# A change to a kernel

A Trainium2 kernel in raw Bass. Each change is traced through the code before it is run; then its result is given, and at the end why.

## The inputs

From the reference program:

~~~python
D_MODEL = 1024
BATCH = 1
SEQ = 512
DEPTH = 1
D_A = D_MODEL
CONV_A_WIDTH = 3
D_R = (D_MODEL * 5) // 4
N_RG_BLOCKS = 10
RG_BLOCK = D_R // N_RG_BLOCKS
CONV_R_WIDTH = 4
RG_C = 8.0
SPLITS = (D_A, 2 * D_A, 3 * D_A, 3 * D_A + D_R, 3 * D_A + 2 * D_R, 3 * D_A + 2 * D_R + D_MODEL)
D_IN = 3 * D_A + 2 * D_R + 2 * D_MODEL
N_EXPERTS = 16
N_GROUPS = 4
EXPERTS_PER_GROUP = N_EXPERTS // N_GROUPS
TOP_K = 2
D_FF_EXPERT = D_MODEL // 2
DN_ALPHA = (2.0 * DEPTH) ** 0.25
DN_BETA = (8.0 * DEPTH) ** -0.25
LN_EPS = 1e-5
kernel_name = 'hybrid_conv_rglru_grouped_moe_deepnorm'
_drawn_inputs = setup_inputs
def setup_inputs(seed: int = 0) -> dict:
    key = jax.random.key(seed)
    ks = jax.random.split(key, 24)
    def nrm(k, shape, scale):
        return jax.random.normal(k, shape, jnp.float32) * scale
    u = jax.random.uniform(ks[10], (DEPTH, D_R), jnp.float32, minval=0.9, maxval=0.999)
    p = u ** (1.0 / RG_C)
    rg_lambda = jnp.log(p) - jnp.log1p(-p)
    return {
        'x': nrm(ks[0], (BATCH, SEQ, D_MODEL), 1.0),
        'w_in': nrm(ks[1], (DEPTH, D_MODEL, D_IN), D_MODEL ** -0.5),
        'conv_a_w': nrm(ks[2], (DEPTH, CONV_A_WIDTH, D_A), CONV_A_WIDTH ** -0.5),
        'w_branch_a': nrm(ks[3], (DEPTH, D_A, D_MODEL), DN_BETA * D_A ** -0.5),
        'conv_r_w': nrm(ks[4], (DEPTH, CONV_R_WIDTH, D_R), CONV_R_WIDTH ** -0.5),
        'conv_r_b': nrm(ks[5], (DEPTH, D_R), 0.01),
        'w_rg_a': nrm(ks[6], (DEPTH, N_RG_BLOCKS, RG_BLOCK, RG_BLOCK), RG_BLOCK ** -0.5),
        'b_rg_a': nrm(ks[7], (DEPTH, N_RG_BLOCKS, RG_BLOCK), 0.01),
        'w_rg_x': nrm(ks[8], (DEPTH, N_RG_BLOCKS, RG_BLOCK, RG_BLOCK), RG_BLOCK ** -0.5),
        'b_rg_x': nrm(ks[9], (DEPTH, N_RG_BLOCKS, RG_BLOCK), 0.01),
        'rg_lambda': rg_lambda,
        'w_branch_r': nrm(ks[11], (DEPTH, D_R, D_MODEL), DN_BETA * D_R ** -0.5),
        'w_out': nrm(ks[12], (DEPTH, D_MODEL, D_MODEL), DN_BETA * D_MODEL ** -0.5),
        'ln1_g': 1.0 + nrm(ks[13], (DEPTH, D_MODEL), 0.02),
        'ln1_b': nrm(ks[14], (DEPTH, D_MODEL), 0.02),
        'w_router': nrm(ks[15], (D_MODEL, N_EXPERTS), D_MODEL ** -0.5),
        'b_router': nrm(ks[16], (N_EXPERTS,), 0.01),
        'w_exp_gate': nrm(ks[17], (DEPTH, N_EXPERTS, D_MODEL, D_FF_EXPERT), D_MODEL ** -0.5),
        'w_exp_up': nrm(ks[18], (DEPTH, N_EXPERTS, D_MODEL, D_FF_EXPERT), D_MODEL ** -0.5),
        'w_exp_down': nrm(ks[19], (DEPTH, N_EXPERTS, D_FF_EXPERT, D_MODEL), DN_BETA * D_FF_EXPERT ** -0.5),
        'ln2_g': 1.0 + nrm(ks[20], (DEPTH, D_MODEL), 0.02),
        'ln2_b': nrm(ks[21], (DEPTH, D_MODEL), 0.02),
    }
def setup_inputs(seed=0):
    import zlib
    import numpy as np
    out = dict(_drawn_inputs(seed))
    spreads = {}
    factors = {'b_rg_a': 84.043, 'b_rg_x': 32.393, 'ln2_g': 25.722, 'ln2_b': 23.947, 'conv_r_b': 2.717}
    for name, (base, spread) in spreads.items():
        noise = np.random.default_rng([zlib.crc32(name.encode()), seed]).standard_normal(out[name].shape)
        drawn = base * np.exp(spread * noise) if base else spread * noise
        out[name] = __import__('jax').numpy.asarray(drawn.astype(out[name].dtype))
    for name, factor in factors.items():
        out[name] = (out[name] * factor).astype(out[name].dtype)
    return out
~~~

## The kernel

This version passes the check below. Parts that the changes do not touch are left out, as marked.

~~~python
from contextlib import ExitStack
import concourse.bass as bass
from concourse import mybir
P = 128
F32 = mybir.dt.float32
F32R = mybir.dt.float32r
BF16 = mybir.dt.bfloat16
I32 = mybir.dt.int32
U32 = mybir.dt.uint32
ACT = mybir.ActivationFunctionType
ALU = mybir.AluOpType
AX = mybir.AxisListType.X
# ... lines 13 to 19 left out
        self.eng, self.sem, self.n = eng, sem, 0
    def link(self, ins):
        ins.then_inc(self.sem, 1)
        self.n = self.n + 1
        self.eng.wait_ge(self.sem, self.n)
# ... lines 25 to 30 left out
def trunk_moe(nc, x, w_in, conv_a_w, w_branch_a, conv_r_w, conv_r_b, w_rg_a, b_rg_a, w_rg_x, b_rg_x,
              rg_lambda, w_branch_r, w_out, ln1_g, ln1_b, w_router, b_router,
              w_exp_gate, w_exp_up, w_exp_down, ln2_g, ln2_b, out):
    _, S, D = x.shape
    DR = conv_r_b.shape[1]
    NE, DF = w_exp_gate.shape[1], w_exp_gate.shape[3]
    GRP = 4
    NG = NE // GRP
    KD, KR, KF = D // P, DR // P, DF // P
    TT = S // P
    ALPHA = 2.0 ** 0.25
    BLOCKS = NE + (2 * S - 1) // (P + 1)
    ROWS = 2 * S
    assert (S, D, DR, NE, DF) == (512, 1024, 1280, 16, 512)
    COL_H, COL_B, COL_C = 0, D, 2 * D
# ... lines 46 to 55 left out
    HALVES = 2
    SH = S // HALVES
    CHUNKS = HALVES * KD // 2
# ... lines 59 to 64 left out
    x1d = nc.dram_tensor("x1d", (ROWS + P, D), F32, kind="Internal").ap()
    ys = nc.dram_tensor("ys", (ROWS + P, D), F32, kind="Internal").ap()
    tab = nc.dram_tensor("tab", (BLOCKS * P, 2), I32, kind="Internal").ap()
    with ExitStack() as ctx:
        base = (nc.sbuf_base + 31) // 32 * 32
        def at(name, kib, shape, dt=F32):
            return nc.alloc_sbuf_tensor_at(name, shape, dt, offset=base + int(kib * KIB))
        def sem(name):
            return ctx.enter_context(nc.semaphore(name))
# ... lines 74 to 86 left out
        rows = at("rows", 102, [P, P])
# ... lines 88 to 100 left out
        x1 = at("x1", 186, [P, TT, D])
        ident = at("ident", 202, [P, P])
        before = at("before", 202.5, [P, P])
        ones = at("ones", 203, [P, P])
        chan = at("chan", 203.5, [P, P])
        wr = at("wr", 204, [P, KD, NE])
        decay = at("decay", 204.5, [P, 8, KR])
        brow = at("brow", 204.875, [P, NE])
        iota_e = at("iota_e", 204.9375, [P, NE])
# ... lines 110 to 113 left out
        slots = at("slots", 206.25, [P, P], BF16)
# ... lines 115 to 117 left out
        plan = at("plan", 205.25, [P, 8], I32)
        pick0 = at("pick0", 204.84375, [P, 4], U32)
        cur = at("cur", 205.28125, [P, 2], I32)
        keys = at("keys", 205.3125, [P, 3, TT])
        tokid = at("tokid", 205.375, [P, TT, 2], BF16)
# ... lines 123 to 128 left out
        chosen = at("chosen", 155.75, [P, 2, TT, NE])
# ... lines 130 to 160 stand in the diff
        small_landed = sem("small_landed")
        masks = sem("masks")
# ... lines 163 to 208 left out
        o_l = sem("o_l")
        o_done = sem("o_done")
        ln1_landed = sem("ln1_landed")
# ... lines 212 to 217 stand in the diff
        logit_done = sem("logit_done")
# ... lines 219 to 223 left out
        plan_done = sem("plan_done")
# ... lines 225 to 231 stand in the diff
        scat = sem("scat")
# ... lines 233 to 240 left out
        d_lo = sem("d_lo")
# ... lines 242 to 247 stand in the diff
        silu_done = sem("silu_done")
# ... lines 249 to 260 left out
        C_CA = lambda k, j: k * KD + j
# ... lines 262 to 268 stand in the diff
                if s < 4:
                    sp.wait_ge(gu_lo, b * 4 + (s - 3))
                else:
                    sp.wait_ge(d_lo, b * 2 + (s - 5))
            if expert is not None:
                sp.wait_ge(gu_lo, 4 * NE)
            e = b if expert is None else expert
            w = (w_exp_gate, w_exp_up, w_exp_down)[s // 2]
            w = w[0, e] if isinstance(e, int) else w[0, ds(e, 1)].rearrange("a k n -> (a k) n")
            if s < 4:
                src = w.rearrange("(k p) n -> p k n", p=P)[:, 4 * (s % 2):4 * (s % 2) + 4, :]
            else:
                src = w.rearrange("(k p) n -> p k n", p=P)[:, :, (s - 4) * DF:(s - 3) * DF]
            sp.dma_start(est[s][:], src).then_inc(e_landed[s], 16)
        @block.sync
        def _(sp):
# ... lines 285 to 309 left out
            for src, n in ((conv_a_w[0].rearrange("k (j c) -> (k j) c", c=P), 3 * KD),
# ... lines 311 to 317 stand in the diff
            load_rg(1, 1)
            sp.dma_start(wr[:], w_router.rearrange("(k p) e -> p k e", p=P)).then_inc(small_landed, 16)
            sp.dma_start(brow[:], b_router.rearrange("(a e) -> a e", a=1).to_broadcast([P, NE])
                         ).then_inc(small_landed, 16)
# ... lines 322 to 351 left out
            for s in range(2):
                load_expert(sp, 0, s)
# ... lines 354 to 372 stand in the diff
            with sp.Fori(3, NE) as b:
# ... lines 374 to 399 left out
        def _(pool):
# ... lines 401 to 421 left out
            nc.gpsimd.iota(vacant[:, :, 0], pattern=[[1, P]], base=ROWS,
                           channel_multiplier=0).then_inc(masks, 1)
            nc.gpsimd.memset(vacant[:, :, 1], 0).then_inc(masks, 1)
            pool.wait_ge(masks, 10)
            pool.wait_ge(tile_done, 20)
            pool.dma_start(tab.rearrange("(b p) w -> b p w", p=P), vacant[0:BLOCKS]).then_inc(tab_cleared, 16)
# ... lines 428 to 459 stand in the diff
                if b >= 4:
# ... lines 461 to 463 left out
            pool.wait_ge(plan_done, 2)
# ... lines 465 to 481 left out
        def _(pe):
# ... lines 483 to 508 left out
            pe.wait_ge(xt_lo, 2)
# ... lines 510 to 516 stand in the diff
                for k in range(K):
# ... lines 518 to 521 left out
                    mm = pe.matmul(bank, s_lo[:, k, :], m_hi[:, k, :], start=False, stop=(k == K - 1))
# ... lines 523 to 563 left out
            for N0, bank, moving, read, K in (
# ... lines 565 to 569 left out
                if N0 == N_GA:
# ... lines 571 to 576 stand in the diff
                n = KR if N0 == N_YR else KD
# ... lines 578 to 581 left out
                with pe.Fori(1, n // 2) as i:
# ... lines 583 to 589 stand in the diff
                for k in range(KD):
                    if t == 0:
                        if h == 0:
# ... lines 593 to 642 stand in the diff
                for q in range(t):
# ... lines 644 to 646 left out
            for q in range(TT):
                mm = pe.matmul(psB[1][:, TT * NE:(TT + 1) * NE], ones_b[:], sel[:, q, :],
                               start=(q == 0), stop=(q == TT - 1))
            mm.then_inc(pos_done, 1)
            def rows_t(b, p, landed, count):
                pe.wait_ge(landed, count)
                if not (isinstance(b, int) and b == 0):
                    pe.wait_ge(xe_l, b)
                for k in range(KD):
# ... lines 656 to 672 stand in the diff
                pe.wait_ge(h_done, b + 1)
                if not first:
                    pe.wait_ge(h_l, b)
                for k in range(KF):
                    mm = pe.transpose(psC[1][:, 0, k * P:(k + 1) * P], hb[:, k * P:(k + 1) * P], ident[:])
                mm.then_inc(h_t, 1)
            def down(b, first=False):
                pe.wait_ge(h_l, b + 1)
                for s in range(2):
# ... lines 682 to 684 left out
                    for k in range(KF):
                        pe.matmul(psB[s], hT_hi[:, k, :], ehi[4 + s][:, k, :], start=(k == 0), stop=False)
                        pe.matmul(psB[s], hT_hi[:, k, :], elo[4 + s][:, k, :], start=False, stop=False)
# ... lines 688 to 708 stand in the diff
                gate_up(b)
                rows_t(b + 1, p, landed, count)
                down(b - 1)
# ... lines 712 to 718 stand in the diff
            hidden_t(NE - 1)
            down(NE - 1)
            pe.wait_ge(plan_done, 2)
# ... lines 722 to 742 left out
        def _(act):
# ... lines 744 to 805 left out
            with act.Fori(0, KD // 2) as i:
                for q in range(2):
                    j, m = 2 * i + q, 3 * q
                    N = lambda n: (6 * i + (N_A + m + n), 3 * i + (N_A + m + n) // 2)
# ... lines 810 to 878 left out
            def e_round(b, s, first=False):
                act.wait_ge(e_landed[s], b * 16 + 16)
                if not first:
                    if s < 4:
                        act.wait_ge(gu_used, b * 4 + (s - 3))
                    else:
# ... lines 885 to 893 stand in the diff
# ... lines 894 to 897 left out
            e_round(0, 1, first=True)
# ... lines 899 to 924 stand in the diff
                    act.wait_ge(h_done, b)
                A(sg[:], psA[0], ACT.Silu).then_inc(silu_done, 1)
            def hidden_round(b, first=False):
                act.wait_ge(h_t, b + 1)
                if not first:
                    act.wait_ge(d_used, b * 2)
                A(hT_hi[:], psC[1][:, 0, :].rearrange("p (k c) -> p k c", c=P), ACT.Copy).then_inc(h_h, 1)
            def y_out(b, s):
                act.wait_ge(d_used, b * 2 + (s + 1))
                if b < 2:
                    act.wait_ge(lists_landed, 16)
                else:
# ... lines 937 to 957 stand in the diff
            y_out(NE - 2, 0)
# ... lines 959 to 983 left out
        def _(dve):
# ... lines 985 to 1066 left out
            def gated_conv(i):
                for q in range(2):
                    j, m = 2 * i + q, 3 * q
                    N = 6 * i + (N_A + m)
# ... lines 1071 to 1089 left out
            def branch_a(i):
                for p in range(2):
                    lo(2 * i + (N_BA + p + 2), p)
                    if p == 0:
                        dve.wait_ge(sq_done, i + 1)
                        q = ds(i * QC, QC)
                        chain.link(V.scalar_tensor_tensor(tf[:, q], zf[:, q], 1.0, tf[:, q], ALU.add, ALU.mult))
# ... lines 1097 to 1102 stand in the diff
                    chain.link(V.tensor_tensor_scan(_tile(zbuf, j), _tile(zbuf, j), _tile(ibuf, j), 0.0,
# ... lines 1104 to 1126 left out
            def gr(i, last):
                for p in range(2):
                    lo(2 * i + (N_GR + p + 2), p, K=KR if last else KD)
# ... lines 1130 to 1135 stand in the diff
                h, q = c // (KD // 2), c % (KD // 2)
                dve.wait_ge(o_h, c + 1)
                V.tensor_tensor(o_lo[h][:, 2 * q:2 * q + 2, :], o_st[c % 3][:], o_hi[h][:, 2 * q:2 * q + 2, :],
                                ALU.subtract).then_inc(o_l, 1)
# ... lines 1140 to 1150 left out
            def e_rest(b, s):
                if s < 4:
                    dve.wait_ge(gu_hi, b * 4 + (s + 1))
                else:
                    dve.wait_ge(d_hi, b * 2 + (s - 3))
                V.tensor_tensor(elo[s][:], est[s][:], ehi[s][:], ALU.subtract).then_inc(gu_lo if s < 4 else d_lo, 1)
# ... lines 1157 to 1163 stand in the diff
                chain.link(V.bn_aggr(st1[:, t, 12:14], st1[:, t, 0:12].rearrange("p (a c) -> p a c", c=6)))
                V.tensor_scalar(st1[:, t, 14:15], st1[:, t, 13:14], LN_EPS, 0.25, ALU.add, ALU.mult).then_inc(var_done, 1)
                dve.wait_ge(std_done, t + 1)
                chain.link(V.reciprocal(st1[:, t, 16:17], st1[:, t, 15:16]))
# ... lines 1168 to 1177 stand in the diff
            def variance(u, n, count, eps=LN_EPS):
                dve.wait_ge(stats_done, count)
                for v in range(u, u + n):
                    ins = V.bn_aggr(stat[:, 24 + 2 * v:26 + 2 * v],
# ... lines 1182 to 1211 left out
            dve.wait_ge(ln1_landed, 32)
# ... lines 1213 to 1220 stand in the diff
                chain.link(V.tensor_tensor(o, a, b, op))
            def red(o, a, op):
                chain.link(V.tensor_reduce(o, a, AX, op))
            ex, iota3 = r16[1], iota_e[:].unsqueeze(1).to_broadcast([P, TT, NE])
            lb, inside = r16[2], r16[4]
            def beats(o, v):
                o = o[:].rearrange("p g (a b) -> p g a b", b=4)
                for d, mine, other in ((1, o[:, :, 0:3, 0], o[:, :, 0:3, 3]),
# ... lines 1229 to 1231 left out
                    ins = V.tensor_tensor(other, v[:, :, d:4], v[:, :, 0:4 - d], ALU.is_gt)
# ... lines 1233 to 1241 stand in the diff
            red(r16[3][:].rearrange("p t e -> p (t e)"), won_e[:].rearrange("p g (e c) -> p (g e) c", c=3), ALU.add)
# ... lines 1243 to 1251 left out
            dve.wait_ge(sel_done, 1)
# ... lines 1253 to 1258 stand in the diff
            at_pos = psB[1][:, 0:TT * NE].rearrange("p (t e) -> p t e", e=NE)
# ... lines 1260 to 1281 stand in the diff
            chain.link(V.tensor_tensor_scan(inc, ones[:, 0:NE], ext, 0.0, ALU.mult, ALU.add))
# ... lines 1283 to 1290 left out
            V.tensor_reduce(rowsum[:, 0, :], row[:], AX, ALU.max)
# ... lines 1292 to 1297 stand in the diff
            tt(paid[0][:], r16[8][:], r16[3][:], ALU.mult)
# ... lines 1299 to 1303 left out
            dve.wait_ge(masks, 6)
            for n in range(2):
# ... lines 1306 to 1319 stand in the diff
                V.tensor_tensor(xe_lo[:], psC[0][:].rearrange("p a (k c) -> p (a k) c", c=P), xe_hi[:],
                                ALU.subtract).then_inc(xe_l, 1)
            def hidden(b, first=False):
                dve.wait_ge(silu_done, b + 1)
                dve.wait_ge(gu_used, b * 4 + 4)
                if not first:
                    dve.wait_ge(h_t, b)
                V.tensor_tensor(hb[:], sg[:], psA[1], ALU.mult).then_inc(h_done, 1)
            def hidden_rest(b):
# ... lines 1329 to 1351 stand in the diff
            hidden_rest(NE - 1)
            e_rest(NE - 1, 5)
            dve.wait_ge(plan_done, 2)
# ... lines 1355 to 1408 left out
~~~

## The check

Each version is built for the chip and then run in the instruction-level simulator with its race detector on. The run must end, and the outputs must be finite and agree with the reference within bounds. A version can fail by a data race, a semaphore race, a deadlock, NaN or inf, wrong values, a read of memory that it has not written, or a refusal by the build. The simulator fills memory that was never written with NaN and refuses most reads of bytes that still belong to an earlier tile. The race detector takes semaphore waits and drains, with what follows from them, as order. Queue order serves between TensorE's matmuls and transposes, except in the row-tile case below; on another engine it does not order a compute instruction's write after an earlier compute instruction's read, whatever the distance. It also counts as data races, when nothing orders them, two engines on one PSUM bank and 32-partition quadrant, reads included; two matmuls from different row tiles of one tiling mode into one bank and quadrant; and two Pool instructions in which different Q7 cores both read or both write the same 16 partitions, the cores being counted from each operand's start partition. A wait on an engine's compute instruction covers its earlier compute instructions. Most reads of SBUF or PSUM bytes last written under another tensor's name are refused, padding included.

## Change 1, to the kernel above

~~~diff
--- before.py
+++ after.py
@@ -130,31 +130,37 @@
         rowsum = at("rowsum", 161.75, [P, 2, TT])
         x1T = at("x1T", 170, [P, TT, KD, P])
         ln1_gb = [at("ln1_g", 92, [P, D]), at("ln1_b", 72, [P, D])]
+        wr_b = at("wr_b", 202.5, [P, KD, NE])
+        folded = at("folded", 207.3125, [P, 2, NE])
+        shift = at("shift", 207.4375, [P, TT, NE])
         o_st = [at(f"o_st{p}", 174 + 4 * p, [P, 2, S]) for p in range(3)]
         o_hi = [at(f"o_hi{h}", o, [P, KD, S], F32R) for h, o in enumerate([76, 106])]
         o_lo = [at(f"o_lo{h}", o, [P, KD, S], F32R) for h, o in enumerate([0, 122])]
         st1 = at("st1", 207, [P, TT, 20])
-        est = [at(f"est{s}", o, [P, 4, DF]) for s, o in enumerate([16, 24, 0, 8, 32, 40])]
-        ehi = [at(f"ehi{s}", o, [P, 4, DF], F32R) for s, o in enumerate([48, 64, 76, 106, 122, 170])]
-        elo = [at(f"elo{s}", o, [P, 4, DF], F32R) for s, o in enumerate([56, 96, 84, 114, 130, 178])]
+        est = [at(f"est{s}", o, [P, 4, DF]) for s, o in enumerate([16, 24, 32, 40, 106, 114])]
+        ehi = [at(f"ehi{s}", o, [P, 4, DF], F32R) for s, o in enumerate([48, 64, 76, 0, 122, 170])]
+        elo = [at(f"elo{s}", o, [P, 4, DF], F32R) for s, o in enumerate([56, 96, 84, 8, 130, 178])]
         xe = [at("xe0", 138, [P, D]), at("xe1", 92, [P, D])]
         xe_hi = at("xe_hi", 142, [P, KD, P], F32R)
         xe_lo = at("xe_lo", 146, [P, KD, P], F32R)
+        xe1_hi = at("xe1_hi", 162, [P, KD, P], F32R)
+        xe1_lo = at("xe1_lo", 166, [P, KD, P], F32R)
         sg = at("sg", 150, [P, DF])
         hb = at("hb", 152, [P, DF])
         hT_hi = at("hT_hi", 154, [P, KF, P], F32R)
         hT_lo = at("hT_lo", 156, [P, KF, P], F32R)
         yb = [at("yb0", 158, [P, D]), at("yb1", 72, [P, D])]
         ln2_gb = at("ln2_gb", 162, [P, 2, D])
-        chosen_by = at("chosen_by", 151, [P, 3, TT, P], BF16)
+        chosen_by = at("chosen_by", 152, [P, 2, TT, P], BF16)
+        first_by = at("first_by", 150, [P, TT, P])
         yg = at("yg", 0, [P, 2, TT, D])
         pairs = [ctx.enter_context(nc.psum_tensor(f"ps{n}", [P, 2, S], F32)) for n in "CDAB"]
         psC = pairs[0:2]
         psA, psB = ([pair[:, i, :] for i in range(2)] for pair in pairs[2:4])
         ps6 = [psC[0][:, 0, :], psC[0][:, 1, :], psC[1][:, 0, :], psC[1][:, 1, :], psB[0], psB[1]]
-        pick_ps = [psA[0], psA[1], psC[1][:, 0, :]]
+        logit_ps = [psB[0][:, t * NE:(t + 1) * NE] for t in range(TT - 1)] + [psB[1][:, 0:NE]]
+        pick_ps = [None, psC[1][:, 0, :], psC[1][:, 1, :]]
         out_ps = [pairs[3], pairs[0], pairs[1], pairs[2]]
-        back_ps = [pairs[0], pairs[1], pairs[0], pairs[1]]
         x_landed = [sem(f"x_landed{t}") for t in range(TT)]
         sp_step = sem("sp_step")
         rows_landed = sem("rows_landed")
@@ -212,6 +218,10 @@
         stats_done = sem("stats_done")
         var_done = sem("var_done")
         std_done = sem("std_done")
+        r_done = sem("r_done")
+        x1_half = sem("x1_half")
+        folding = sem("folding")
+        fold_t = sem("fold_t")
         x1_done = sem("x1_done")
         x1_t = sem("x1_t")
         x1T_done = sem("x1T_done")
@@ -225,7 +235,9 @@
         trash_zeroed = sem("trash_zeroed")
         tab_cleared = sem("tab_cleared")
         x1_stored = sem("x1_stored")
+        x1_again = sem("x1_again")
         key_done = sem("key_done")
+        first_done = sem("first_done")
         by_done = sem("by_done")
         pick_t = sem("pick_t")
         pick_done = sem("pick_done")
@@ -242,6 +254,9 @@
         d_used = sem("d_used")
         xe_landed = [sem(f"xe_landed{p}") for p in range(2)]
         more_landed = sem("more_landed")
+        x0_t = sem("x0_t")
+        x0_h = sem("x0_h")
+        x0_l = sem("x0_l")
         xe_t = sem("xe_t")
         xe_h = sem("xe_h")
         xe_l = sem("xe_l")
@@ -262,7 +277,9 @@
         C_CR = lambda k, j: 3 * KD + k * KR + j
         C_CB = 3 * KD + 4 * KR
         C_BA, C_BX, C_LAM = C_CB + KR, C_CB + 2 * KR, C_CB + 3 * KR
-        NROW = C_LAM + KR
+        C_G = C_LAM + KR
+        C_BN = C_G + KD
+        NROW = C_BN + KD
         block = ctx.enter_context(nc.Block())
         def load_expert(sp, b, s, expert=None, again=False):
             if again or b > 0:
@@ -311,7 +328,9 @@
                            (conv_r_w[0].rearrange("k (j c) -> (k j) c", c=P), 4 * KR),
                            (conv_r_b[0].rearrange("(j c) -> j c", c=P), KR),
                            (b_rg_a[0], KR), (b_rg_x[0], KR),
-                           (rg_lambda[0].rearrange("(j c) -> j c", c=P), KR)):
+                           (rg_lambda[0].rearrange("(j c) -> j c", c=P), KR),
+                           (ln1_g[0].rearrange("(j c) -> j c", c=P), KD),
+                           (ln1_b[0].rearrange("(j c) -> j c", c=P), KD)):
                 sp.dma_start(rows[r:r + n, :], src).then_inc(rows_landed, 16)
                 r += n
             load_rg(0, 0)
@@ -354,19 +373,23 @@
             for q, v in enumerate((ln1_g, ln1_b)):
                 sp.dma_start(ln1_gb[q][:], v.to_broadcast([P, D])).then_inc(ln1_landed, 16)
             load_out(7)
-            for s in (4, 5):
-                load_expert(sp, 0, s)
-            sp.wait_ge(o_done, TT)
             for s in (2, 3):
                 load_expert(sp, 0, s)
             for s in range(2):
                 load_expert(sp, 1, s)
-            for t in range(TT):
+            for t in range(TT - 1):
                 sp.wait_ge(x1_done, t + 1)
                 sp.dma_start(x1d[t * P:(t + 1) * P, :], x1[:, t, :]).then_inc(x1_stored, 16)
+            sp.wait_ge(o_done, HALVES * TT)
+            for s in (4, 5):
+                load_expert(sp, 0, s)
+            sp.wait_ge(x1_done, TT)
+            sp.dma_start(x1d[S - P:S, :], x1[:, TT - 1, :]).then_inc(x1_stored, 16)
+            for s in range(2, 4):
+                load_expert(sp, 1, s)
             for t in range(TT):
-                sp.dma_start(x1d[S + t * P:S + (t + 1) * P, :], x1[:, t, :]).then_inc(x1_stored, 16)
-            for s in range(2, 6):
+                sp.dma_start(x1d[S + t * P:S + (t + 1) * P, :], x1[:, t, :]).then_inc(x1_again, 16)
+            for s in range(4, 6):
                 load_expert(sp, 1, s)
             for s in range(4):
                 load_expert(sp, 2, s)
@@ -428,32 +451,29 @@
             pool.dma_start(x1d[ROWS:ROWS + P, :], zero[:]).then_inc(trash_zeroed, 16)
             pool.wait_ge(tab_cleared, 16)
             pool.wait_ge(trash_zeroed, 16)
-            def gather(b, idx):
-                pool.indirect_dma_start(out=xe[b % 2][:], out_offset=None, in_=x1d,
+            def gather(b, idx, n=ROWS):
+                pool.indirect_dma_start(out=xe[b % 2][:], out_offset=None, in_=x1d[0:n, :],
                                         in_offset=bass.IndirectOffsetOnAxis(ap=idx, axis=0),
-                                        bounds_check=ROWS - 1, oob_is_err=False).then_inc(xe_landed[b % 2], 16)
+                                        bounds_check=n - 1, oob_is_err=False).then_inc(xe_landed[b % 2], 16)
             def scatter(b, idx):
                 pool.wait_ge(y_evac, b * 2 + 2)
                 pool.indirect_dma_start(out=ys, out_offset=bass.IndirectOffsetOnAxis(ap=idx, axis=0),
                                         in_=yb[b % 2][:], in_offset=None, bounds_check=ROWS - 1,
                                         oob_is_err=False).then_inc(y_stored[b % 2] if b < NE - 1 else more_stored, 16)
-            pool.wait_ge(x1_stored, 32 * TT)
-            pool.wait_ge(pick_done, 1)
-            gather(0, pick0[:, 0:1])
-            pool.wait_ge(pick_done, 2)
-            gather(1, pick0[:, 1:2])
+            pool.wait_ge(x1_stored, 16 * TT)
+            for e in (1, 2):
+                pool.wait_ge(pick_done, e)
+                gather(e, pick0[:, e:e + 1], S)
             pool.wait_ge(dest_done, 1)
             for n in range(2):
                 for t in range(TT):
                     pool.indirect_dma_start(
                         out=tab, out_offset=bass.IndirectOffsetOnAxis(ap=dest[:, n, t:t + 1], axis=0),
                         in_=pick[:, n, t, :], in_offset=None).then_inc(scat, 16)
-            pool.wait_ge(xe_t, 1)
-            pool.wait_ge(pick_done, 3)
-            gather(2, pick0[:, 2:3])
             pool.wait_ge(scat, 16 * 2 * TT)
             pool.dma_start(lists[:], tab.rearrange("(b p) w -> p b w", p=P)).then_inc(lists_landed, 16)
             pool.wait_ge(lists_landed, 16)
+            pool.wait_ge(x1_again, 16 * TT)
             for b in range(3, NE):
                 pool.wait_ge(xe_t, b - 1)
                 gather(b, lists[:, b, 0:1].bitcast(U32))
@@ -510,7 +530,7 @@
             first_half(range(2))
             x_back(3)
             first_half(range(2, KD))
-            pe.wait_ge(rows_landed, 16 * 6)
+            pe.wait_ge(rows_landed, 16 * 8)
             pe.transpose(psB[0][:, 0:NROW], rows[0:NROW, :], ident[0:NROW, 0:NROW]).then_inc(chan_t, 1)
             def product(bank, stat, moving, K, ready=None):
                 (s_hi, s_lo), (m_hi, m_lo) = stat, moving
@@ -571,6 +591,12 @@
                     pe.wait_ge(ya_done, KD)
                 if N0 == N_GR:
                     pe.wait_ge(hg_done, KR)
+                    pe.wait_ge(folding, 1)
+                    for n in range(2):
+                        for k in range(KD):
+                            mm = pe.matmul(psC[0][:, 0, n * NE:(n + 1) * NE], ones[:], (wr, wr_b)[n][:, k, :],
+                                           start=(k == 0), stop=(k == KD - 1))
+                    mm.then_inc(fold_t, 1)
                 if N0 == N_BR:
                     pe.wait_ge(ga_read, KD)
                     pe.wait_ge(hg_l, KR)
@@ -583,7 +609,7 @@
                     for p in range(2):
                         pe.wait_ge(read, 2 * i + (p - 1))
                         tile(2 * i + (N0 + p), p, bank[p], moving, K)
-            def out_tile(h, t):
+            def out_tile(h, t, between=None):
                 if t == TT - 1:
                     pe.wait_ge(mf_done, KD)
                 cols = slice(t * P, (t + 1) * P)
@@ -593,50 +619,55 @@
                             pe.wait_ge(mg_l, k + 1)
                         if k % 2 == 0:
                             pe.wait_ge(o_l, h * KD // 2 + k // 2 + 1)
+                    if between is not None and k == KD // 2:
+                        between()
                     pe.matmul(out_ps[t][:, h, :], mg_hi[:, k, cols], o_hi[h][:, k, :], start=(k == 0), stop=False)
                     pe.matmul(out_ps[t][:, h, :], mg_lo[:, k, cols], o_hi[h][:, k, :], start=False, stop=False)
                     mm = pe.matmul(out_ps[t][:, h, :], mg_hi[:, k, cols], o_lo[h][:, k, :], start=False,
                                    stop=(k == KD - 1))
                 mm.then_inc(o_done, 1)
-            def x1_back(t):
-                pe.wait_ge(x1_done, t + 1)
-                if t < 2:
-                    pe.wait_ge(stats_done, TT + t + 2)
-                else:
-                    pe.wait_ge(x1T_done, t - 1)
-                for k in range(KD):
-                    mm = pe.transpose(back_ps[t][:, k // 4, (k % 4) * P:(k % 4 + 1) * P],
+            def r_back(t, h):
+                pe.wait_ge(r_done, h * TT + t + 1)
+                for k in range(4 * h, 4 * h + 4):
+                    mm = pe.transpose(out_ps[t][:, h, (k % 4) * P:(k % 4 + 1) * P],
                                       x1[:, t, k * P:(k + 1) * P], ident[:])
-                mm.then_inc(x1_t, 1)
+                return mm
+            def rows_back(t):
+                r_back(t, 0)
+                r_back(t, 1).then_inc(x1_t, 1)
             def warm(n, bank=psB[1]):
                 for _ in range(n):
                     pe.matmul(bank, ehi[0][:, 0, 0:P], ehi[0][:, 0, :], start=True, stop=True)
+            def router_part(t, ks):
+                for k in ks:
+                    mm = pe.matmul(logit_ps[t], x1T[:, t, k, :], wr[:, k, :],
+                                   start=(k == 0), stop=(k == KD - 1))
+                return mm
             def router(t):
                 pe.wait_ge(x1T_done, t + 1)
-                for k in range(KD):
-                    mm = pe.matmul(psB[0][:, t * NE:(t + 1) * NE], x1T[:, t, k, :], wr[:, k, :],
-                                   start=(k == 0), stop=(k == KD - 1))
-                mm.then_inc(logit_done, 1)
+                router_part(t, range(KD)).then_inc(logit_done, 1)
+            def between_2():
+                rows_back(1)
+                router(0)
+            def between_3():
+                rows_back(2)
+                r_back(3, 0).then_inc(x1_t, 1)
             pe.wait_ge(gr_read, KD)
-            pe.wait_ge(small_landed, 32)
             for t in range(TT):
                 out_tile(0, t)
-            for t in range(TT - 1):
-                out_tile(1, t)
-            x1_back(0)
-            out_tile(1, TT - 1)
+            out_tile(1, 0)
+            out_tile(1, 1, lambda: rows_back(0))
+            out_tile(1, 2, between_2)
+            out_tile(1, 3, between_3)
+            router(1)
+            router(2)
+            r_back(3, 1).then_inc(x1_t, 1)
+            pe.wait_ge(x1T_done, TT)
+            router_part(3, range(0, 4))
+            pe.wait_ge(x1T_done, TT + 1)
+            router_part(3, range(4, KD)).then_inc(logit_done, 1)
             pe.wait_ge(gu_hi, 1)
-            x1_back(1)
-            x1_back(2)
-            router(0)
-            router(1)
-            warm(3)
-            router(2)
-            warm(2)
-            x1_back(3)
-            warm(4)
-            router(3)
-            warm(9)
+            warm(14, psC[1][:, 1, :])
             pe.wait_ge(sel_done, 1)
             pe.wait_ge(masks, 8)
             for t in range(TT):
@@ -656,17 +687,21 @@
                     mm = pe.transpose(psC[0][:, k // 4, (k % 4) * P:(k % 4 + 1) * P],
                                       xe[p][:, k * P:(k + 1) * P], ident[:])
                 mm.then_inc(xe_t, 1)
-            def gate_up(b, first=False):
-                pe.wait_ge(xe_l, b + 1)
-                for s in range(4):
+            def gate_up(b, first=False, parts=range(4), rows=None):
+                x_hi, x_lo = rows or (xe_hi, xe_lo)
+                if not first:
+                    pe.wait_ge(xe_l, b + 1)
+                for s in parts:
+                    if first and s < 2:
+                        pe.wait_ge((x0_l, xe_l)[s], 1)
                     if s % 2 == 0 and not first:
                         pe.wait_ge((silu_done, h_done)[s // 2], b)
                     pe.wait_ge(gu_lo, b * 4 + (s + 1))
                     for k in range(4):
                         q = 4 * (s % 2) + k
-                        pe.matmul(psA[s // 2], xe_hi[:, q, :], ehi[s][:, k, :], start=(q == 0), stop=False)
-                        pe.matmul(psA[s // 2], xe_hi[:, q, :], elo[s][:, k, :], start=False, stop=False)
-                        mm = pe.matmul(psA[s // 2], xe_lo[:, q, :], ehi[s][:, k, :], start=False,
+                        pe.matmul(psA[s // 2], x_hi[:, q, :], ehi[s][:, k, :], start=(q == 0), stop=False)
+                        pe.matmul(psA[s // 2], x_hi[:, q, :], elo[s][:, k, :], start=False, stop=False)
+                        mm = pe.matmul(psA[s // 2], x_lo[:, q, :], ehi[s][:, k, :], start=False,
                                        stop=(q == KD - 1))
                     mm.then_inc(gu_used, 1)
             def hidden_t(b, first=False):
@@ -688,21 +723,37 @@
                         mm = pe.matmul(psB[s], hT_lo[:, k, :], ehi[4 + s][:, k, :], start=False,
                                        stop=(k == KF - 1))
                     mm.then_inc(d_used, 1)
-            warm(4, psB[0])
-            for e in range(3):
-                pe.wait_ge(by_done, e + 1)
+            def picks(e):
+                for q in range(TT):
+                    mm = pe.matmul(pick_ps[e][:, 0:2], chosen_by[:, e - 1, q, :], tokid[:, q, :],
+                                   start=(q == 0), stop=(q == TT - 1))
+                mm.then_inc(pick_t, 1)
+            warm(6, psB[0])
+            pe.wait_ge(x1_done, TT - 1)
+            pe.wait_ge(x1_half, 1)
+            for k in range(KD):
+                if k == 4:
+                    pe.wait_ge(x1_done, TT)
                 for t in range(TT):
-                    mm = pe.matmul(pick_ps[e][:, 0:2], chosen_by[:, e, t, :], tokid[:, t, :],
-                                   start=(t == 0), stop=(t == TT - 1))
-                mm.then_inc(pick_t, 1)
-            warm(14, psB[0])
-            rows_t(0, 0, xe_landed[0], 16)
-            warm(9, psB[0])
-            gate_up(0, first=True)
+                    if k == 0:
+                        pe.wait_ge(first_done, t + 1)
+                    mm = pe.matmul(psC[0][:, k // 4, (k % 4) * P:(k % 4 + 1) * P], x1[:, t, k * P:(k + 1) * P],
+                                   first_by[:, t, :], start=(t == 0), stop=(t == TT - 1))
+                if k == 3:
+                    mm.then_inc(x0_t, 1)
+                    pe.wait_ge(by_done, 1)
+                    picks(1)
+            mm.then_inc(xe_t, 1)
+            gate_up(0, first=True, parts=range(1))
+            pe.wait_ge(by_done, 2)
+            picks(2)
+            gate_up(0, first=True, parts=range(1, 2))
             rows_t(1, 1, xe_landed[1], 16)
+            gate_up(0, first=True, parts=range(2, 4))
+            gate_up(1, parts=range(2), rows=(xe1_hi, xe1_lo))
             hidden_t(0, first=True)
-            gate_up(1)
-            rows_t(2, 0, xe_landed[0], 32)
+            gate_up(1, parts=range(2, 4), rows=(xe1_hi, xe1_lo))
+            rows_t(2, 0, xe_landed[0], 16)
             down(0, first=True)
             hidden_t(1)
             def turn(b, p, landed, count):
@@ -712,7 +763,7 @@
                 hidden_t(b)
             with pe.Fori(1, NE // 2 - 1) as i:
                 turn(2 * i, 1, xe_landed[1], i * 16 + 16)
-                turn(2 * i + 1, 0, xe_landed[0], i * 16 + 32)
+                turn(2 * i + 1, 0, xe_landed[0], i * 16 + 16)
             turn(NE - 2, 1, xe_landed[1], NE // 2 * 16)
             gate_up(NE - 1)
             down(NE - 2)
@@ -885,9 +936,10 @@
                         act.wait_ge(d_used, b * 2 + (s - 5))
                 A(ehi[s][:], est[s][:], ACT.Copy).then_inc(gu_hi if s < 4 else d_hi, 1)
             act.wait_ge(mg_l, KD)
-            def x1_copy(t):
-                act.wait_ge(x1_t, t + 1)
-                A(x1T[:, t], back_ps[t][:].rearrange("p a (k c) -> p (a k) c", c=P), ACT.Copy).then_inc(x1T_done, 1)
+            def rT_copy(t, halves=(0, 1)):
+                lo, n = 4 * halves[0], 4 * len(halves)
+                A(x1T[:, t, lo:lo + n], out_ps[t][:, halves[0]:halves[-1] + 1, :].rearrange("p a (k c) -> p (a k) c", c=P),
+                  ACT.Copy).then_inc(x1T_done, 1)
             def std(t):
                 act.wait_ge(var_done, t + 1)
                 A(st1[:, t, 15:16], st1[:, t, 14:15], ACT.Sqrt).then_inc(std_done, 1)
@@ -899,26 +951,35 @@
             o_round(7)
             std(0)
             act.wait_ge(o_done, TT)
+            act.wait_ge(o_l, CHUNKS)
+            act.wait_ge(x1_t, 1)
+            rT_copy(0)
             e_round(0, 2, first=True)
             std(1)
-            act.wait_ge(o_l, CHUNKS)
-            x1_copy(0)
+            act.wait_ge(x1_t, 2)
+            rT_copy(1)
+            e_round(0, 3, first=True)
             std(2)
-            x1_copy(1)
+            act.wait_ge(x1_t, 3)
+            rT_copy(2)
+            act.wait_ge(x1_t, 4)
+            rT_copy(3, (0,))
+            act.wait_ge(x1_t, 5)
+            rT_copy(3, (1,))
             std(3)
-            x1_copy(2)
-            act.wait_ge(o_done, HALVES * TT)
-            e_round(0, 3, first=True)
-            x1_copy(3)
+            A(decay[:, 7, 0:1], ones[:, 0:1], ACT.Exp)
             act.wait_ge(lmax_done, 1)
             A(r16[1][:], r16[0][:], ACT.Exp).then_inc(exp_done, 1)
+            act.wait_ge(o_done, HALVES * TT)
             e_round(0, 4, first=True)
-            e_round(0, 5, first=True)
             def rows_round(b, first=False):
                 act.wait_ge(xe_t, b + 1)
                 if not first:
                     act.wait_ge(gu_used, b * 4)
                 A(xe_hi[:], psC[0][:].rearrange("p a (k c) -> p (a k) c", c=P), ACT.Copy).then_inc(xe_h, 1)
+            def rows_half(q):
+                A(xe_hi[:, 4 * q:4 * q + 4], psC[0][:, q, :].rearrange("p (k c) -> p k c", c=P), ACT.Copy
+                  ).then_inc((x0_h, xe_h)[q], 1)
             def silu(b, first=False):
                 act.wait_ge(gu_used, b * 4 + 2)
                 if not first:
@@ -937,21 +998,42 @@
                     act.wait_ge(y_stored[b % 2], b // 2 * 16)
                 A(yb[b % 2][:, s * DF:(s + 1) * DF], psB[s], ACT.Copy,
                   scale=lists[:, b, 1:2].bitcast(F32)).then_inc(y_evac, 1)
-            rows_round(0, first=True)
-            def turn(b, prev=True, first=False):
+            act.wait_ge(x0_t, 1)
+            rows_half(0)
+            act.wait_ge(xe_t, 1)
+            rows_half(1)
+            def turn(b):
                 e_round(b + 1, 0)
                 e_round(b + 1, 1)
-                silu(b, first)
+                silu(b)
                 rows_round(b + 1)
                 e_round(b + 1, 2)
                 e_round(b + 1, 3)
                 for s in range(2):
-                    if prev:
-                        e_round(b, 4 + s)
-                        y_out(b - 1, s)
-                hidden_round(b, first)
-            turn(0, prev=False, first=True)
-            for b in range(1, NE - 1):
+                    e_round(b, 4 + s)
+                    y_out(b - 1, s)
+                hidden_round(b)
+            e_round(1, 0)
+            e_round(1, 1)
+            act.wait_ge(xe_t, 2)
+            A(xe1_hi[:], psC[0][:].rearrange("p a (k c) -> p (a k) c", c=P), ACT.Copy).then_inc(xe_h, 1)
+            silu(0, first=True)
+            e_round(0, 5, first=True)
+            e_round(1, 2)
+            e_round(1, 3)
+            hidden_round(0, first=True)
+            e_round(2, 0)
+            e_round(2, 1)
+            silu(1)
+            act.wait_ge(xe_t, 3)
+            A(xe_hi[:], psC[0][:].rearrange("p a (k c) -> p (a k) c", c=P), ACT.Copy).then_inc(xe_h, 1)
+            e_round(2, 2)
+            e_round(2, 3)
+            for s in range(2):
+                e_round(1, 4 + s)
+                y_out(0, s)
+            hidden_round(1)
+            for b in range(2, NE - 1):
                 turn(b)
             silu(NE - 1)
             e_round(NE - 1, 4)
@@ -1097,6 +1179,12 @@
                         V.tensor_tensor(xf[:, q], xf[:, q], tf[:, q], ALU.mult).then_inc(bt_done, 1)
             chain.loop(KD // 2, branch_a, 1)
             dve.wait_ge(bt_done, 4)
+            dve.wait_ge(small_landed, 32)
+            dve.wait_ge(masks, 3)
+            for v, c0 in ((wr_b, C_BN), (wr, C_G)):
+                chain.link(V.tensor_tensor(v[:], wr[:],
+                                           chan[:, c0:c0 + KD].unsqueeze(2).to_broadcast([P, KD, NE]), ALU.mult))
+            dve.sem_inc(folding, 1)
             def gelu_r(i):
                 for p in range(2):
                     j = 2 * i + p
@@ -1130,6 +1218,9 @@
             with dve.Fori(0, KD // 2 - 1) as i:
                 gr(i, False)
             gr(KD // 2 - 1, True)
+            dve.wait_ge(fold_t, 1)
+            V.tensor_copy(folded[:, 0, :], psC[0][:, 0, 0:NE])
+            chain.link(V.tensor_tensor(folded[:, 1, :], psC[0][:, 0, NE:2 * NE], brow[:], ALU.add))
             dve.wait_ge(gr_read, KD)
             dve.wait_ge(m_done, KD)
             def o_rest(c):
@@ -1157,7 +1248,8 @@
             def residual(h, t):
                 row = x1[:, t, h * S:(h + 1) * S]
                 dve.wait_ge(o_done, h * TT + t + 1)
-                chain.link(V.scalar_tensor_tensor(row, row, ALPHA, out_ps[t][:, h, :], ALU.mult, ALU.add))
+                V.scalar_tensor_tensor(row, row, ALPHA, out_ps[t][:, h, :], ALU.mult, ALU.add).then_inc(r_done, 1)
+                dve.wait_ge(r_done, h * TT + t + 1)
                 V.bn_stats(st1[:, t, 6 * h:6 * h + 6], row).then_inc(stats_done, 1)
             def norm(t):
                 dve.wait_ge(stats_done, TT + t + 1)
@@ -1168,10 +1260,22 @@
                 chain.link(V.scalar_tensor_tensor(st1[:, t, 17:18], st1[:, t, 16:17], st1[:, t, 14:15], st1[:, t, 15:16],
                                                   ALU.mult, ALU.add))
                 chain.link(V.reciprocal(st1[:, t, 18:19], st1[:, t, 17:18]))
+                chain.link(V.tensor_tensor(st1[:, t, 19:20], st1[:, t, 12:13], st1[:, t, 18:19], ALU.mult))
+                chain.link(V.scalar_tensor_tensor(shift[:, t, :], folded[:, 0, :], st1[:, t, 19:20], folded[:, 1, :],
+                                                  ALU.mult, ALU.subtract))
+            def spread(t):
+                dve.wait_ge(x1_t, t + 1)
                 chain.link(V.scalar_tensor_tensor(x1[:, t, :], x1[:, t, :], st1[:, t, 12:13], ln1_gb[0][:],
                                                   ALU.subtract, ALU.mult))
                 V.scalar_tensor_tensor(x1[:, t, :], x1[:, t, :], st1[:, t, 18:19], ln1_gb[1][:],
                                        ALU.mult, ALU.add).then_inc(x1_done, 1)
+            def spread_half(t, h, done):
+                cols = slice(h * S, (h + 1) * S)
+                dve.wait_ge(x1_t, 5)
+                chain.link(V.scalar_tensor_tensor(x1[:, t, cols], x1[:, t, cols], st1[:, t, 12:13], ln1_gb[0][:, cols],
+                                                  ALU.subtract, ALU.mult))
+                V.scalar_tensor_tensor(x1[:, t, cols], x1[:, t, cols], st1[:, t, 18:19], ln1_gb[1][:, cols],
+                                       ALU.mult, ALU.add).then_inc(done, 1)
             def moments(halves, u):
                 for h, half in enumerate(halves):
                     V.bn_stats(stat[:, 12 * u + 6 * h:12 * u + 6 * h + 6], half).then_inc(stats_done, 1)
@@ -1213,8 +1317,8 @@
             for t in range(TT):
                 residual(1, t)
                 norm(t)
-            e_rest(0, 2)
-            dve.wait_ge(small_landed, 32)
+                if t < TT - 1:
+                    spread(t)
             def b16(v):
                 return v.unsqueeze(2).to_broadcast([P, TT, NE])
             def tt(o, a, b, op):
@@ -1233,9 +1337,11 @@
                 chain.link(ins)
             def fours(v):
                 return v[:].rearrange("p t (g e) -> p (t g) e", e=GRP)
-            dve.wait_ge(logit_done, TT)
-            tt(lb[:], psB[0][:, 0:TT * NE].rearrange("p (t e) -> p t e", e=NE),
-               brow[:].unsqueeze(1).to_broadcast([P, TT, NE]), ALU.add)
+            for t in range(TT):
+                dve.wait_ge(logit_done, max(t + 1, TT - 1))
+                ins = V.scalar_tensor_tensor(lb[:, t, :], logit_ps[t], st1[:, t, 18:19],
+                                             shift[:, t, :], ALU.mult, ALU.subtract)
+            chain.link(ins)
             red(r1[0][:], lb[:], ALU.max)
             V.tensor_tensor(r16[0][:], lb[:], b16(r1[0][:]), ALU.subtract).then_inc(lmax_done, 1)
             beats(won_e, fours(lb))
@@ -1253,6 +1359,7 @@
             for e in range(3):
                 ins = V.tensor_scalar(keys[:, e, :], sel[:, :, e], -1000.0, 1000.0, ALU.mult, ALU.add)
             chain.link(ins)
+            spread_half(TT - 1, 0, x1_half)
             dve.wait_ge(pos_done, 1)
             cnt, ext, inc, bb = (r16[n][:, 0, :] for n in (9, 10, 11, 12))
             pos, row = r16[13], r16[14]
@@ -1260,22 +1367,23 @@
             def listed(e):
                 dve.wait_ge(key_done, e + 1)
                 for t in range(TT):
-                    ins = V.tensor_scalar(chosen_by[:, e, t, :], slots[:], keys[:, e, t:t + 1], None, ALU.is_equal)
+                    ins = V.tensor_scalar(chosen_by[:, e - 1, t, :], slots[:], keys[:, e, t:t + 1], None, ALU.is_equal)
                 ins.then_inc(by_done, 1)
             def picked(e):
-                dve.wait_ge(pick_t, e + 1)
+                dve.wait_ge(pick_t, e)
                 V.tensor_scalar(pick0[:, e:e + 1], pick_ps[e][:, 0:1], pick_ps[e][:, 1:2],
                                 None, ALU.add).then_inc(pick_done, 1)
             for e in range(3):
                 V.tensor_tensor(keys[:, e, :], keys[:, e, :], at_pos[:, :, e], ALU.add).then_inc(key_done, 1)
-            listed(0)
+            dve.wait_ge(key_done, 1)
+            for t in range(TT):
+                V.tensor_scalar(first_by[:, t, :], slots[:], keys[:, 0, t:t + 1], None, ALU.is_equal
+                                ).then_inc(first_done, 1)
+            spread_half(TT - 1, 1, x1_done)
             listed(1)
-            picked(0)
             listed(2)
             V.tensor_copy(pos[:], at_pos)
             chain.link(V.tensor_copy(cnt, psB[1][:, TT * NE:(TT + 1) * NE]))
-            picked(1)
-            picked(2)
             chain.link(V.tensor_scalar(ext, cnt, float(P), None, ALU.is_gt))
             for n in range(2, TT):
                 chain.link(V.scalar_tensor_tensor(ext, cnt, float(n * P), ext, ALU.is_gt, ALU.add))
@@ -1292,6 +1400,14 @@
             red(r1[1][:], row[:], ALU.add)
             chain.link(V.tensor_tensor(rowsum[:, 1, :], r1[1][:], rowsum[:, 0, :], ALU.subtract))
             chain.link(V.tensor_scalar(dest[:], rowsum[:], -1.0, None, ALU.add))
+            picked(1)
+            def rows_half(q):
+                dve.wait_ge((x0_h, xe_h)[q], 1)
+                V.tensor_tensor(xe_lo[:, 4 * q:4 * q + 4], psC[0][:, q, :].rearrange("p (k c) -> p k c", c=P),
+                                xe_hi[:, 4 * q:4 * q + 4], ALU.subtract).then_inc((x0_l, xe_l)[q], 1)
+            rows_half(0)
+            rows_half(1)
+            picked(2)
             paid = [r16[6], r16[7]]
             tt(r16[8][:], ex[:], sel[:], ALU.mult)
             tt(r16[3][:], row[:], b16(rowsum[:, 0, :]), ALU.is_equal)
@@ -1306,14 +1422,7 @@
                 ins = V.scalar_tensor_tensor(pick[:, n, :, 1].bitcast(F32), r1[5 + n][:], 1.0 / ALPHA, r1[8][:],
                                              ALU.mult, ALU.mult)
             ins.then_inc(dest_done, 1)
-            more_n = BLOCKS - NE
-            below, owner = chosen[:].rearrange("p a t e -> p (a t) e")[:, 0:more_n], rowsum[:].rearrange("p a t -> p (a t)")[:, 0:more_n]
-            tt(below, inc.unsqueeze(1).to_broadcast([P, more_n, NE]),
-               iota_e[:, 0:more_n].unsqueeze(2).to_broadcast([P, more_n, NE]), ALU.is_le)
-            red(owner, below, ALU.add)
-            chain.link(V.tensor_scalar(owner, owner, float(NE - 1), None, ALU.min))
-            chain.link(V.tensor_copy(plan[:, 0:more_n], owner))
-            V.tensor_copy(plan[:, 7:8], inc[:, NE - 1:NE]).then_inc(plan_done, 2)
+            e_rest(0, 2)
             e_rest(0, 3)
             def rows_rest(b):
                 dve.wait_ge(xe_h, b + 1)
@@ -1329,23 +1438,45 @@
                 dve.wait_ge(h_h, b + 1)
                 V.tensor_tensor(hT_lo[:], psC[1][:, 0, :].rearrange("p (k c) -> p k c", c=P), hT_hi[:],
                                 ALU.subtract).then_inc(h_l, 1)
-            rows_rest(0)
-            def turn(b, prev=True, first=False):
+            def turn(b):
                 e_rest(b + 1, 0)
                 e_rest(b + 1, 1)
-                if first:
-                    e_rest(b, 4)
-                    e_rest(b, 5)
-                hidden(b, first)
+                hidden(b)
                 rows_rest(b + 1)
                 e_rest(b + 1, 2)
                 e_rest(b + 1, 3)
-                if prev:
-                    e_rest(b, 4)
-                    e_rest(b, 5)
+                e_rest(b, 4)
+                e_rest(b, 5)
                 hidden_rest(b)
-            turn(0, prev=False, first=True)
-            with dve.Fori(1, NE - 1) as b:
+            e_rest(1, 0)
+            dve.wait_ge(xe_h, 2)
+            V.tensor_tensor(xe1_lo[:], psC[0][:].rearrange("p a (k c) -> p (a k) c", c=P), xe1_hi[:],
+                            ALU.subtract).then_inc(xe_l, 1)
+            e_rest(1, 1)
+            more_n = BLOCKS - NE
+            below, owner = chosen[:].rearrange("p a t e -> p (a t) e")[:, 0:more_n], rowsum[:].rearrange("p a t -> p (a t)")[:, 0:more_n]
+            tt(below, inc.unsqueeze(1).to_broadcast([P, more_n, NE]),
+               iota_e[:, 0:more_n].unsqueeze(2).to_broadcast([P, more_n, NE]), ALU.is_le)
+            red(owner, below, ALU.add)
+            chain.link(V.tensor_scalar(owner, owner, float(NE - 1), None, ALU.min))
+            chain.link(V.tensor_copy(plan[:, 0:more_n], owner))
+            V.tensor_copy(plan[:, 7:8], inc[:, NE - 1:NE]).then_inc(plan_done, 2)
+            hidden(0, first=True)
+            e_rest(0, 4)
+            e_rest(1, 2)
+            e_rest(1, 3)
+            hidden_rest(0)
+            e_rest(0, 5)
+            e_rest(2, 0)
+            e_rest(2, 1)
+            hidden(1)
+            rows_rest(2)
+            e_rest(2, 2)
+            e_rest(2, 3)
+            e_rest(1, 4)
+            e_rest(1, 5)
+            hidden_rest(1)
+            with dve.Fori(2, NE - 1) as b:
                 turn(b)
             hidden(NE - 1)
             e_rest(NE - 1, 4)
~~~

### Trace

1. Inventory, in diff order.
   - Allocations: new `wr_b`, `folded`, `shift`, `xe1_hi/lo`, `first_by`. `est`, `ehi[3]`, `elo[3]` and `chosen_by` move. New `logit_ps` and `pick_ps`; `back_ps` goes.
   - Semaphores: `r_done`, `x1_half`, `folding`, `fold_t`, `x1_again`, `first_done`, `x0_t/h/l`.
   - `rows` gains ln1_g and ln1_b.
   - SP: loads and stores reordered. Pool: block 0's gather dropped, the others narrowed to S rows.
   - PE: fold matmuls, transposes of the raw residual, block 0 formed by a one-hot matmul, peeled blocks 0 and 1.
   - ACT: `rT_copy`, `rows_half`, peeled turns.
   - DVE: scaled router weights, shift, split spread, later plan, loop from 2.

2. Space and rows. `st1` is 4·20·4 = 320 B, ending at 207.3125. `folded` is 128 B, to 207.4375, and `shift` 256 B, to 207.6875 KiB. Usable SBUF is about 208 KiB, so about 320 B remain if the aligned base costs nothing beyond the scratch. NROW = 24+40+40+8+8 = 120, within 128. Eight row DMAs match `rows_landed, 16 * 8`.

3. Algebra. `wr_b` = w·b is made before `wr` becomes w·g, each linked. st18 = 1/σ and st19 = mean/σ. `shift` = G·mean/σ − (B+brow), and lb = raw/σ − `shift`, which is the normalised logit.

4. Fold order. PE waits `folding`, which follows both chained products and `small_landed, 32`. Two groups in one bank run one after the other; the second start clears bits, not finished data, as the PSUM page of the Trainium skill states. Is `psC[0]` bank 0 overwritten before DVE copies it? The next printed writer is `out_tile(0, 1)`. PE has by then passed `o_l` 4, incremented by DVE after the folded copies. The banks of the GR and BR products are left out, as are the last readers of `before` under `wr_b`; neither can be judged.

5. Out phase, counts. `r_back(t,h)` waits `r_done` h·4+t+1, so the residual's PSUM read is over. `rows_back(0)` runs inside `out_tile(1, 1)`, writing pair B while C bank 1 accumulates. `rows_back(1)` goes to C during D; `rows_back(2)` to D and `r_back(3,0)` to psA[0] while psA[1] accumulates. No open group shares a bank.

6. Out phase, cycle? DVE `spread(0)` waits x1_t 1, which needs r_done 5, already given. `norm(1)` needs std 2; ACT reaches it after `rT_copy(0)` and `e_round(0,2)`, whose est[2] load has no later dependency. `rows_back(2)` needs r_done 7, then x1_t 3 and 4. Routers 1 and 2 need x1T_done 2 and 3, both available. `r_back(3,1)` needs r_done 8 and gives x1_t 5, `rT_copy` half 1, `std(3)`, `norm(3)`. No cycle.

7. Does `spread` destroy r before PE has read it? It waits x1_t t+1, and `spread_half` waits 5. The bn_stats reads are covered by `stats_done` in `norm`.

8. Logits. t = 0..2 sit in psB[0], t = 3 in psB[1]. DVE waits 3, 3, 3, 4, so it reads psB[0] while PE may write only psB[1]. PE's first write to psB[0] follows x1T_done 1. `warm(14)` uses D bank 1, last read before x1T_done 3.

9. SBUF overlays. ehi[2] 76..84 and ehi[3] 0..8 lie in the h = 0 weights; ACT waited `o_done, TT`. est[4], est[5] at 106..122 follow o_done 8 on SP; ehi[4] at 122 follows it on ACT. x1T from 174 covers o_st and follows `o_l, CHUNKS`. ehi[5] over x1T is written after gu_used 2, beyond all router matmuls. xe1 at 92 covers ln1_g: Pool waits x1_stored 64, which implies x1_done 4.

10. Block 0. The stationary x1 columns by `first_by` give [column, slot], the transposed rows. k = 0..3 need columns 0..511: x1_done 3 plus x1_half; k = 4 waits x1_done 4. Unfilled slots give zeros, finite. ACT reads bank 0 after x0_t while PE writes bank 1. DVE follows through x0_h, xe_h. Part 0 waits x0_l, part 1 xe_l 1. `first_by` (150..152) is overwritten by silu(0) after gu_used 2, and `chosen_by` (152..154) by hidden(0) after gu_used 4. Earlier tenants of 150..151 are left out.

11. Picks. picks(1) goes to D bank 0 and picks(2) to D bank 1; pick_t 1, 2 match `picked`. DVE reaches picked(2) after `rows_half(1)`, needing xe_t 1 and no pick but the first. PE reaches picks(2) after x0_l, which precedes it on DVE. No cycle. The gathers read x1d[0:512] while SP writes rows 512..1023: disjoint. Gather 3 waits x1_again 64, which needs gu_lo 4, and `e_rest(0,3)` supplies it without Pool.

12. Landing counts. xe0 holds blocks 2, 4, ...: block 2 at 16, block 4 (i = 1) at 32 = i·16+16. xe1: block 1 at 16, block 3 at 32, block 15 at 128. Gather 3 waits xe_t 2, after rows_t(1) read xe1.

13. Peeled blocks. rows_t(1) writes psC[0] after xe_l 1, xe_t 2. ACT writes xe1_hi, then silu(0) after gu_used 2. gate_up(1) parts 0 and 1 wait silu_done 1, gu_lo 5 and 6, filling psA[0] while hidden(0) reads psA[1]. Then h_done 1, h_t 1, hidden_round(0), h_l 1. Parts 2, 3 need gu_lo 7, 8 from ACT rounds at gu_used 3, 4. rows_t(2) waits xe_l 2; xe_hi is rewritten after gu_used 6, xe_lo after xe_h 3. d_hi and d_lo keep the order (0,4), (0,5), (1,4), (1,5).

14. Loop and ends. DVE's loop starts at 2 with xe_l 3, h_done 2, and ends at 14 as before. ACT turn(2) waits gu_used 9 first; `rows_round(3)` waits 12.

15. Late plan. It overwrites `chosen` (155.75) and `rowsum`, and reads `inc`. hT_hi is written only after h_t 1, which follows hidden(0), later on DVE than the plan. yb0, 158..162, is written after d_used 1, also later.

16. xe1_hi/lo occupy 162..170, the bytes of `ln2_gb`. Its load is left out and cannot be judged.

17. Same-engine DVE pairs. `rows_half` writes separate halves and waits across ACT. The four lb rows are disjoint with the last linked. `first_by` waits key_done 1, `listed` waits e+1. `scalar_tensor_tensor` on `logit_ps` has one PSUM tensor input, which is legal.

18. Weighing. No printed line yields a fault. The riskiest new access is PE reading x1 for block 0 while DVE finishes tile 3; `pe.wait_ge(x1_half, 1)` and `pe.wait_ge(x1_done, TT)` close it. Residual risk lies in unseen tenants of 162..170, `before` and the product banks. The forecast is a pass.

Verdict before the run: it passes the check (chance of passing: 77 in 100).

### Result

The version passed the check. It also gave the right result on a Trainium2 chip.

## Why change 1 passed

A near version failed with a data race:

~~~text
PsumBankConflict: PSUM bank conflict (core 0): DVE READ(psB) and the earlier PE WRITE(psB) both use PSUM bank 6, partitions 0-31, and nothing orders them: the earlier instruction is PE instruction #2287 and engine DVE is only synchronized with PE instructions through #2279.
Prior Instruction I-2440 :  PE Matmult out=[dt.float32@psB_set+48:[[1024, 128], [1, 16]]] in=[dt.float32@wr_91_set+112:[[128, 128], [1, 16]], dt.float32@x1T_157_set+3968:[[4096, 128], [1, 128]]] start_tensor_calc=False stop_tensor_calc=True tile_size=(128, 128) tile_position=(0, 0)  update:S[logit_done]++1
[cut]
~~~

From that version to this one (the hunks that bear on the fault; 11 others are left out):

~~~diff
--- before.py
+++ after.py
@@ -159,4 +159,5 @@
         psA, psB = ([pair[:, i, :] for i in range(2)] for pair in pairs[2:4])
         ps6 = [psC[0][:, 0, :], psC[0][:, 1, :], psC[1][:, 0, :], psC[1][:, 1, :], psB[0], psB[1]]
+        logit_ps = [psB[0][:, t * NE:(t + 1) * NE] for t in range(TT - 1)] + [psB[1][:, 0:NE]]
         pick_ps = [None, psC[1][:, 0, :], psC[1][:, 1, :]]
         out_ps = [pairs[3], pairs[0], pairs[1], pairs[2]]
@@ -639,5 +641,5 @@
             def router_part(t, ks):
                 for k in ks:
-                    mm = pe.matmul(psB[0][:, t * NE:(t + 1) * NE], x1T[:, t, k, :], wr[:, k, :],
+                    mm = pe.matmul(logit_ps[t], x1T[:, t, k, :], wr[:, k, :],
                                    start=(k == 0), stop=(k == KD - 1))
                 return mm
@@ -666,5 +668,5 @@
             router_part(3, range(4, KD)).then_inc(logit_done, 1)
             pe.wait_ge(gu_hi, 1)
-            warm(14)
+            warm(14, psC[1][:, 1, :])
             pe.wait_ge(sel_done, 1)
             pe.wait_ge(masks, 8)
@@ -1324,6 +1339,6 @@
                 return v[:].rearrange("p t (g e) -> p (t g) e", e=GRP)
             for t in range(TT):
-                dve.wait_ge(logit_done, t + 1)
-                ins = V.scalar_tensor_tensor(lb[:, t, :], psB[0][:, t * NE:(t + 1) * NE], st1[:, t, 18:19],
+                dve.wait_ge(logit_done, max(t + 1, TT - 1))
+                ins = V.scalar_tensor_tensor(lb[:, t, :], logit_ps[t], st1[:, t, 18:19],
                                              shift[:, t, :], ALU.mult, ALU.subtract)
             chain.link(ins)
~~~

Riskiest is the logit hand-over. DVE starts on tiles 0 to 2 while PE may still be forming tile 3, and a PSUM bank and quadrant admits one engine at a time (a rule of the checker and of the PSUM page of the Trainium skill).

The near version put all four tiles in psB[0] and waited `dve.wait_ge(logit_done, t + 1)`. The message names a PE write at psB+48, columns 48 to 63, so tile 3, updating `logit_done`, in bank 6, which is psB[0]. DVE knew PE only through #2279, eight instructions before #2287. That fits the last transpose behind x1_t 5, followed by tile 3's eight matmuls (likely). The read is therefore likely that of an earlier tile.

Here `[psB[1][:, 0:NE]]` moves tile 3 to another bank. `max(t + 1, TT - 1)` holds the first reads until tiles 0 to 2 are complete, and tile 3's read waits for 4. The partner edit `warm(14, psC[1][:, 1, :])` matters too: the default psB[1] would have overwritten tile 3's logits with nothing to order it against DVE's read (not run).

The trace in hindsight. The forecast was right. Step 8 decided it: waits 3, 3, 3, 4, tile 3 in psB[1], `warm(14)` away from it. Recounted, these hold, as do NROW 120 and the landing counts 16, 32 and 128.

Step 1 is false: "Pool: block 0's gather dropped, the others narrowed to S rows". Only blocks 1 and 2 pass `S`; from block 3 on, `gather` keeps n=ROWS. Step 11 had the right scope.

Step 18 ranked the block 0 read of x1 as riskiest; the near run points at the logit banks. Steps 4, 10 and 16 left open the product banks, `before`, the earlier tenants of 150 to 151 and `ln2_gb`; the pass shows no fault there.

To carry over. When a reader starts on finished tiles while TensorE still forms another, check that the unfinished tile lies in a different PSUM bank or quadrant and that the reader's first wait covers every tile in its own bank and quadrant. Then check that filler matmuls with a default bank do not land in the new one.
